# A change to a kernel

A Trainium2 kernel in raw Bass. Each change is traced through the code before it is run; then its result is given, and at the end why.

## The inputs

From the reference program:

~~~python
D_MODEL = 1024
BATCH = 1
SEQ = 512
DEPTH = 1
N_MIXERS = 3
NORM_EPS = 1e-6
RW_HEAD = 64
RW_HEADS = D_MODEL // RW_HEAD
RW_WIDTH = RW_HEADS * RW_HEAD
RW_DECAY_RANK = 64
RW_AAA_RANK = 64
RW_VRES_RANK = 32
RW_GN_EPS = 64e-5
SSD_EXPAND = 2
SSD_WIDTH = SSD_EXPAND * D_MODEL
SSD_HEAD = 64
SSD_HEADS = SSD_WIDTH // SSD_HEAD
SSD_GROUPS = 8
SSD_STATE = 128
SSD_CONV = 4
SSD_CHUNK = 128
SSD_CONV_DIM = SSD_WIDTH + 2 * SSD_GROUPS * SSD_STATE
SB_HEAD = 64
SB_HEADS = D_MODEL // SB_HEAD
SB_WIDTH = SB_HEADS * SB_HEAD
SB_BLOCK = 128
SB_SCALE = 1.0 / math.sqrt(SB_HEAD)
CTX_LEN = 256
GRID_W = 64
F_WIDTH = D_MODEL // 2
F_GROUPS = 4
F_GROUP_DIM = F_WIDTH // F_GROUPS
HEAD_DIM = 64
NA_WIDTH = D_MODEL - F_WIDTH
NA_HEADS = NA_WIDTH // HEAD_DIM
MIX_WIDTH = F_WIDTH + NA_WIDTH
IN_COLS = 2 * F_WIDTH + 4 * NA_WIDTH
WIN_ROWS_MAX = 8
WIN_COLS = 16
EPS = 1e-6
NEG_INF = -1e30
_drawn_inputs = setup_inputs
def setup_inputs(seed=0):
    out = dict(first_inputs(seed))
    for name, value in second_inputs(seed + 1).items():
        if name != "x":
            out[name + "_2"] = value
    return out
def setup_inputs(seed=0):
    import zlib
    import numpy as np
    out = dict(_drawn_inputs(seed))
    spreads = {}
    factors = {'l0_w_up': 5.234,
     'l0_k_k': 3.035,
     'l0_gn_b': 8.0,
     'norm_g_2': 7.303,
     'b_ada_2': 3.648,
     'q_norm_g_2': 8.0,
     'k_norm_g_2': 8.0,
     'rel_bias_2': 46.808}
    for name, (base, spread) in spreads.items():
        noise = np.random.default_rng([zlib.crc32(name.encode()), seed]).standard_normal(out[name].shape)
        drawn = base * np.exp(spread * noise) if base else spread * noise
        out[name] = __import__('jax').numpy.asarray(drawn.astype(out[name].dtype))
    for name, factor in factors.items():
        out[name] = (out[name] * factor).astype(out[name].dtype)
    return out
~~~

## The kernel

This version passes the check below. Parts that the changes do not touch are left out, as marked.

~~~python
import math
from contextlib import ExitStack
import numpy as np
import concourse.bass as bass
from concourse import mybir
T, D, P = 512, 1024, 128
KT, NT = D // P, T // P
PAIRS, HEADS, HD = 8, 16, 64
BLK = 16
LEVELS = 2
CH, NE = 64, T // 64
BATCHES, UNITS = 4, 16
ORDER = [(e, hb) for hb in range(2) for e in range(3)] + [(e, hb) for e in range(3, NE) for hb in range(2)]
GROUPS = len(ORDER)
PLACE = {eh: g for g, eh in enumerate(ORDER)}
DONE_BY = [max(PLACE[e, hb] for e in (2 * j, 2 * j + 1) for hb in range(2)) + 1 for j in range(NT)]
CTX, NAH, GW, GH = 256, 8, 64, 8
# ... lines 18 to 45 left out
        at, w = CONST[name]
# ... lines 47 to 69 left out
    at = np.concatenate([np.arange(GH, GH + 252), np.arange(1, 4), [0]])
# ... lines 71 to 75 left out
def rwkv_then_grid_block(nc, x, vecs, consts, dft_t, near, w_in, w_up, a_up, w_out,
# ... lines 77 to 79 left out
    MUL, ADD, SUB, MAX = ALU.mult, ALU.add, ALU.subtract, ALU.max
    stack = ExitStack()
    with stack:
        def sem(name):
            return stack.enter_context(nc.semaphore(name))
        END, SMALL_W = 53208, 652
        arena_byte = (nc.sbuf_base + 31) // 32 * 32
        arena = stack.enter_context(nc.sbuf_tensor("arena", [P, END], f32))
        banks = [stack.enter_context(nc.psum_tensor(f"bank{b}", [P, 512], f32)) for b in range(8)]
# ... lines 89 to 115 left out
        ident, heads1, gram_mask = con("ident"), con("heads"), con("gram")
# ... lines 117 to 131 left out
        CST = small(8)
# ... lines 133 to 140 left out
        roomA = Room(base, END)
# ... lines 142 to 156 left out
        as_mix = lambda at: arena[:, at:at + 4096].rearrange("p (c t) -> p c t", c=KT)
        MIXES = [None, None, XI[1], as_mix(v_at), XI[0], DX]
        XHI, XLO = [{m: [rounded(f"{n}{m}_{c}", at + c * T, T) for c in range(KT)] for m, at in places}
# ... lines 160 to 163 left out
        b1 = roomA.at
        LOW = roomA.take(512)
        UPS = roomA.take(1024)
        side = [slice(HD * i, HD * i + HD) for i in range(2)]
        SIGW, CSUM, E2, KMOD = [roomA.take(512) for _ in range(4)]
        SQ2 = [roomA.take(512) for _ in range(2)]
        root_b = roomA.take(520)
        ROOT = [roomA.take(512), root_b[:, 0:512]]
        E1 = root_b.rearrange("p (e t) -> p e t", e=NE)
        RKT = [ROOT[0], SQ2[1]]
# ... lines 174 to 189 stand in the diff
        RH = roomB2.take(256).rearrange("p (c n) -> p c n", c=4)
        SAV = roomB2.take(1024).rearrange("p (g c h n) -> p g c h n", g=2, c=4, h=2)
        ST = roomB2.take(512).rearrange("p (c n) -> p c n", c=PAIRS)
        STMP = roomB2.take(256).rearrange("p (c n) -> p c n", c=4)
        YL_ = roomB2.take(LEVELS * 256)
        YL = YL_.rearrange("p (l c n) -> p l c n", l=LEVELS, c=4)
        yt3 = roomB2.take(3072)
        YT = [yt3[:, 1024 * i:1024 * i + 1024] for i in range(3)] + [arena[:, xi0 + 2048:xi0 + 3072]]
        YG = [y.rearrange("p (c t) -> p c t", c=KT) for y in YT]
        Z_BANKS, SA_BANK, RHS_BANK, Y_BANK, MODS_BANK = (banks[0], banks[2]), banks[1], banks[6], banks[7], 3
        z_out = [b[:, 0:P].rearrange("p (c n) -> p c n", c=4) for b in Z_BANKS]
        corners = [[b[:, P * w + P:P * w + 2 * P].rearrange("p (c n) -> p c n", c=4) for w in range(2)] for b in Z_BANKS]
        rhs_out, y_out = [b[:, 0:256].rearrange("p (c n) -> p c n", c=4) for b in (RHS_BANK, Y_BANK)]
        sa_out, s_out = [SA_BANK[:, a:a + 256].rearrange("p (c n) -> p c n", c=4) for a in (0, 256)]
        dlo = Room(base, base + 16384)
        XNP = dlo.take(KT * PADT).rearrange("p (c t) -> p c t", c=KT)
        MIX = XNP[:, :, 0:T]
# ... lines 207 to 255 left out
        bank_full = [sem(f"bank_full{b}") for b in range(8)]
        bank_free = [sem(f"bank_free{b}") for b in range(8)]
        weights_here = [sem(f"weights_here{s}") for s in range(3)]
        consts_rest = sem("consts_rest")
        consts_here, ups_here, x_again, ctx_here, rel_here, wx_here = [
            sem(n) for n in ("consts_here", "ups_here", "x_again", "ctx_here", "rel_here", "wx_here")]
# ... lines 262 to 268 stand in the diff
        k_scaled, k_squared = sem("k_scaled"), sem("k_squared")
        csum_ready, decays_ready, kmod_ready, rk_ready, kappa_ready, bonus_done = [
            sem(n) for n in ("csum_ready", "decays_ready", "kmod_ready", "rk_ready", "kappa_ready",
                             "bonus_done")]
        xn_rounded, xn_split, weights_split_d = sem("xn_rounded"), sem("xn_split"), sem("weights_split_d")
        mx_rounded, mx_split, mx_split_d, w2_rounded, w2_split = [
            sem(n) for n in ("mx_rounded", "mx_split", "mx_split_d", "w2_rounded", "w2_split")]
        weights_rounded, weights_split, mix_rough, mix_rounded = [
# ... lines 277 to 283 stand in the diff
        mods_block, pv_done, sums_inverted = sem("mods_block"), sem("pv_done"), sem("sums_inverted")
        sums_spread = sem("sums_spread")
        mods_copied = sem("mods_copied")
        z_ready, y_ready, x_grown, x_added = [[sem(f"{n}{l}") for l in range(LEVELS)] for n in
                                              ("z_ready", "y_ready", "x_grown", "x_added")]
        rhs_ready, values_made, rhs_copied, sa_ready, sa_copied, v_beside, y_made, s_made, s_updated, y_copied = [
            sem(n) for n in ("rhs_ready", "values_made", "rhs_copied", "sa_ready", "sa_copied", "v_beside", "y_made", "s_made",
                             "s_updated", "y_copied")]
        centred, gn_squared, gn_sums, gn_root, y_normed, bv_ready, y_gated = [
            sem(n) for n in ("centred", "gn_squared", "gn_sums", "gn_root", "y_normed", "bv_ready", "y_gated")]
        n2_root, cn_root, cn_ready, xn_ready, mods_ready, pads_ready, gdiag_ready = [
            sem(n) for n in ("n2_root", "cn_root", "cn_ready", "xn_ready", "mods_ready", "pads_ready", "gdiag_ready")]
        qk_squared, qk_done = sem("qk_squared"), sem("qk_done")
        gate2_tanh, bm_ready, masked, out_ready, folded, sines_out = [
            sem(n) for n in ("gate2_tanh", "bm_ready", "masked", "out_ready", "folded", "sines_out")]
# ... lines 299 to 304 left out
        split_g = len(stream)
# ... lines 306 to 320 left out
        class Steps:
            def __init__(self, eng, s):
                self.eng, self.s, self.n = eng, s, 0
# ... lines 324 to 326 left out
            def wait(self):
                self.eng.wait_ge(self.s, self.n)
# ... lines 329 to 331 left out
        where, uses = {}, [0] * 8
        block_key = {}
        def arrived(eng, key):
            b, n = where[key]
            eng.wait_ge(bank_full[b], n)
            return banks[b]
        def free(ins, key):
            ins.then_inc(bank_free[where[key][0]], 1)
# ... lines 340 to 349 stand in the diff
        def halves2(ap, b, s):
            v = ap.rearrange("p u (m s b) -> p u m s b", s=2, b=b)
            return v[:, :, :, s, :]
# ... lines 353 to 363 left out
        MODS_BY = {g: {} for g in range(-1, GROUPS + 5)}
# ... lines 365 to 369 left out
        def _(pe):
            mm = nc.tensor.matmul
# ... lines 372 to 377 left out
            def out_bank(key, b):
                if uses[b]:
                    pe.wait_ge(bank_free[b], uses[b])
                uses[b] += 1
                where[key] = (b, uses[b])
                return banks[b]
            turn = [0]
            def next_bank(key, n=6):
                turn[0] = (turn[0] + 1) % n
                return out_bank(key, turn[0])
            def full(ins, key):
                ins.then_inc(bank_full[where[key][0]], 1)
                block_key[taken[0] - 1] = key
            def split_weights():
                if taken[0] in SPLIT_A:
                    pe.wait_ge(weights_split, SPLIT_A.index(taken[0]) + 1)
                else:
                    pe.wait_ge(weights_split_d, SPLIT_D.index(taken[0]) + 1)
                weights()
                i = (taken[0] - 1) % 3
                return WLO[i], WHI[i]
            def split_product(o, w_lo, w_hi, x_lo, x_hi, k):
                wk = slice(k * P, (k + 1) * P)
                mm(o[:, :], w_hi[:, wk], x_hi, start=(k == 0), stop=False)
                mm(o[:, :], w_hi[:, wk], x_lo, start=False, stop=False)
                return mm(o[:, :], w_lo[:, wk], x_hi, start=False, stop=(k == KT - 1))
# ... lines 404 to 431 left out
            for m, name in ((2, "k"), (3, "r")):
                for c in range(KT):
                    lo, hi = split_weights()
                    o = next_bank((name, c))
                    for k in range(KT):
                        if c == 0:
                            pe.wait_ge(mixed, KT * (m - 2) + k + 1)
# ... lines 439 to 453 left out
            def bonus(c):
# ... lines 455 to 473 left out
            for c in range(KT):
                o = [next_bank((name, c)) for name in ("w", "a")]
                for s, name in ((0, "w"), (1, "a")):
                    mm(o[s][:, :], UPS[side[s], c * P:(c + 1) * P], LOW[side[s], :], start=True, stop=True)\
# ... lines 478 to 480 left out
                pe.wait_ge(mixed, KT * 3)
                b, h = divmod(c, 2)
                o = next_bank(("v", b, h))
                for i in range(2):
# ... lines 485 to 487 left out
                    if c and i == 0:
                        bonus(c - 1)
                full(last, ("v", b, h))
                if c == 0:
                    turn_norm(KT - 1)
                if c >= 1:
# ... lines 494 to 508 stand in the diff
                o = [out_bank(("gram", g, h), 4 + h) for h in range(2)]
                for i in range(4):
                    c = 4 * hb + i
                    for s in range(2):
                        for h in range(2):
                            src = (AB, KB)[s]
                            last = mm(o[h][side[h ^ s], i * P:(i + 1) * P], src[side[h], c, at], AR[side[h], :, c, at],
                                      start=True, stop=True, skip_group_check=True)
                            if i == 3 and s == 1:
                                last.then_inc(bank_full[4 + h], 1)
            def turned(g):
                e, hb = ORDER[g]
                at = slice(e * CH, (e + 1) * CH)
                o = [out_bank(("turn", g, h), 4 + h) for h in range(2)]
                for i in range(4):
                    for s in range(2):
                        for h in range(2):
                            src = (AB, KB)[s]
                            last = mm(o[h][side[h ^ s], i * CH:(i + 1) * CH], src[side[h], 4 * hb + i, at],
                                      ident[side[h], side[h]], start=True, stop=True, skip_group_check=True)
                            if i == 3 and s == 1:
                                last.then_inc(bank_full[4 + h], 1)
            def off_product(g, l):
                if l == 0:
                    pe.wait_ge(expanded, g + 1)
                    for h in range(2):
                        stored(pe, ("gram", g, h))
                else:
                    pe.wait_ge(x_added[l - 1], g + 1)
                if g:
# ... lines 539 to 546 stand in the diff
                    if l == 0 and g >= 2:
                        rhs_values(g - 2, i)
            def grow(g, l):
# ... lines 550 to 556 stand in the diff
                        last = mm(corners[l][1][side[h], i, :], y, halves(xt, BLK << l, 1), start=True, stop=True,
                                  skip_group_check=True)
# ... lines 559 to 569 stand in the diff
                    last.then_inc(values_made if e else rhs_ready, 1)
            def from_state(g):
                e, hb = ORDER[g]
                if e == 0:
                    return
                at = slice(e * CH, (e + 1) * CH)
                pe.wait_ge(s_updated, PLACE[e - 1, hb] + 1)
                pe.wait_ge(values_made, sum(ORDER[i][0] > 0 for i in range(g + 1)))
                for i in range(4):
                    c = 4 * hb + i
                    for h in range(2):
                        last = mm(rhs_out[side[h], i, :], AR[side[h], 0, c, at], ST[side[h], c, :], start=False,
                                  stop=True, skip_group_check=True)
                last.then_inc(rhs_ready, 1)
            def scan_sa(g):
                e, hb = ORDER[g]
                at = slice(e * CH, (e + 1) * CH)
                pe.wait_ge(rhs_copied, g + 1)
                pe.wait_ge(x_added[LEVELS - 1], g + 1)
# ... lines 589 to 598 stand in the diff
                    if e:
                        for h in range(2):
                            mm(y_out[side[1 - h], i, :], AR[side[h], 1, c, at], ST[side[h], c, :], start=(i == 0),
                               stop=False, skip_group_check=True)
            def scan_out(g):
                e, hb = ORDER[g]
                pe.wait_ge(sa_copied, 2 * (g + 1))
                pe.wait_ge(v_beside, 2 * (g + 1))
                if e == 0:
# ... lines 608 to 614 stand in the diff
                    for h in range(2):
                        stored(pe, ("turn", g, h))
                    for i in range(4):
                        for h in range(2):
                            last = mm(s_out[side[h], i, :], BK[:, g % 3, h, i, :], SAV[:, g % 2, i, h, :], start=True,
                                      stop=True, skip_group_check=True)
                    last.then_inc(s_made, 1)
            def modulation(n):
                w = weights()
                if n == 0:
                    out_bank("mods", MODS_BANK)
                for r in range(2):
                    for q in range(4):
                        k = 2 * q + r
                        last = mm(banks[MODS_BANK][32 * q:32 * q + 32, 0:256], SILC[:, k, :], w[:, k, :], start=(r == 0),
# ... lines 630 to 632 left out
            def turn_mods(n):
# ... lines 634 to 638 left out
                if n == 11:
                    last.then_inc(bank_full[MODS_BANK], 1)
            def turn_y(j, piece):
# ... lines 642 to 646 left out
                o = out_bank((name, j, h), 3) if j < NT - 1 else next_bank((name, j, h))
                ov = o.rearrange("p (a k e t) -> p a k e t", a=2, k=2, e=2)
                for a in range(2):
                    for e in range(2):
                        first = (h * 512 + e * 256 if src is YT[j] else e * 512 + h * 256) + a * P
                        last = nc.tensor.transpose(ov[:, a, :, e, :], src[:, first:first + P], ident)
                last.then_inc(bank_full[where[name, j, h][0]], 1)
            def mods_here(g, k):
                n = MODS_BY[g].get(k)
                if n is None:
                    return
                if n:
# ... lines 659 to 668 stand in the diff
                now, nxt, old = 0 <= g < GROUPS, g + 1 < GROUPS, 0 < g <= GROUPS
                if nxt:
                    off_product(g + 1, 0)
# ... lines 672 to 676 left out
                if 0 <= g - 2 < GROUPS:
                    scan_out(g - 2)
                if old:
# ... lines 680 to 692 stand in the diff
                mods_here(g, 1)
                mods_here(g, 2)
                if 9 <= g < 17:
# ... lines 696 to 700 left out
            def project_y(t, h):
# ... lines 702 to 705 left out
                o = next_bank(("o", t, h))
# ... lines 707 to 741 left out
            def xn_output(name, c):
                lo, hi = split_weights()
# ... lines 744 to 904 left out
            for nb in range(4):
                weights()
                slot = (taken[0] - 1) % 3
                for th in range(2):
                    o = next_bank(("z", nb, th))
# ... lines 910 to 913 left out
                    for i in range(2):
                        at = slice((2 * th + i) * P, (2 * th + i + 1) * P)
                        for k in (4, 5, 6, 7, 0, 1, 2, 3):
# ... lines 917 to 920 left out
                            mm(oi, MXHI[k][:, at], W2HI[nb][:, wk], start=(k == 4), stop=False)
                            mm(oi, MXHI[k][:, at], W2LO[slot][:, wk], start=False, stop=False)
                            last = mm(oi, MXLO[k][:, at], W2HI[nb][:, wk], start=False, stop=(k == 3))
                    full(last, ("z", nb, th))
# ... lines 925 to 931 stand in the diff
                            first = (4 * b + 2 * q + s) * P * BLK * BLK + h * 2 * T * BLK
                            src = bass.AP(inv_dram.tensor, first, [[BLK, CH], [CH * BLK, 2 * NE], [1, BLK]])
                            dst = XST[side[h], b, s, q * 2:q * 2 + 2].rearrange("p c e n -> p (c e) n")
                            sp.dma_start(dst, src).then_inc(inv_back[b], 16)
            x_t = x.rearrange("(t p) n -> p t n", p=P)
            for t in range(NT):
                sp.dma_start(V[:, t, :], x_t[:, t, :]).then_inc(x_here[t], 16)
# ... lines 939 to 945 stand in the diff
                    if isinstance(key, int):
                        sp.wait_ge(mods_block, key)
                    else:
                        arrived(sp, key)
                sp.dma_start(block_view(n), src).then_inc(weights_here[n % 3], 16)
                if n == 2:
                    sp.dma_start(UPS[side[0], :], w_up).then_inc(ups_here, 16)
                    sp.dma_start(UPS[side[1], :], a_up).then_inc(ups_here, 16)
                if n == 43:
                    sp.wait_ge(y_made, GROUPS)
                    sp.dma_start(XR, x_t).then_inc(x_again, 16)
                    sp.dma_start(WX, cols(w_out, 768, 256)[0]).then_inc(wx_here, 16)
                    sp.wait_ge(y_gated, 2 * NT)
                    sp.dma_start(CX, ctx_x.rearrange("(t p) n -> p t n", p=P)).then_inc(ctx_here, 16)
                if n == 46:
                    sp.dma_start(NEAR, near).then_inc(rel_here, 16)
                    for cl in range(16):
                        src = bass.AP(rel_bias.tensor, RBPAD + 7 - cl, [[31, GH], [RB + 2 * RBPAD, NAH], [1, RBW]])
                        sp.dma_start(REL[cl * GH:(cl + 1) * GH, :], src).then_inc(rel_here, 16)
            for i in range(8):
                nb, th = divmod(i, 2)
                sp.wait_ge(out_ready, i + 1)
                sp.dma_start(out.rearrange("(t p) n -> p t n", p=P)[:, 2 * th:2 * th + 2, 256 * nb:256 * nb + 256],
                             OUTB[i % 4]).then_inc(out_stored[i % 4], 16)
            for s in out_stored:
                sp.wait_ge(s, 32)
        @block.scalar
        def _(act):
# ... lines 974 to 991 left out
            for t in (2, 3):
                act.wait_ge(x_here[t], 16)
                A(V[:, t, :], V[:, t, :], ACT.Copy, scale=rstd[:, t:t + 1]).then_inc(x_scaled, 1)
# ... lines 995 to 998 left out
            def round_weights(i):
                n = (SPLIT_A + SPLIT_D)[i]
                act.wait_ge(weights_here[n % 3], 16 * (n // 3 + 1))
                A(WHI[n % 3][:, :], WR[n % 3][:, 0:1024], ACT.Copy).then_inc(weights_rounded, 1)
            def round_mix(m, c):
                act.wait_ge(mix_rough, KT * nth_split[m] + c + 1)
                A(XHI[m][c][:, :], MIXES[m][:, c, :], ACT.Copy).then_inc(mix_rounded, 1)
# ... lines 1006 to 1033 left out
            for c in range(KT):
# ... lines 1035 to 1040 left out
                free(A(AR[:, 1, c, :], arrived(act, ("r", c))[:, :], ACT.Copy), ("r", c))
                free(A(KINV[c % 2], arrived(act, ("kss", c))[:, 0:2 * NT], ACT.Sqrt), ("kss", c))
            spread_norm(KT - 1)
            def copy_l(c):
                for h in range(2):
# ... lines 1046 to 1049 left out
                    free(A(LTS[h], o[:, :], ACT.Copy), ("lt", c, h))
                    stored(act, ("lt", c, h))
                    dst = bass.AP(lt_dram.tensor, at * NT * P * (P + 1), [[P, P], [P * (P + 1), NT], [1, P]])
                    act.dma_start(dst, LTS[h].rearrange("p (j t) -> p j t", j=NT)).then_inc(lt_out[h], 16)
            def fetch_blocks(q):
                for h in range(2):
                    act.wait_ge(lt_out[h], 32 * (q + 1))
                src = bass.AP(lt_dram.tensor, q * UNITS * P * (P + 1), [[BLK * (P + 1), P], [P, BLK], [1, BLK]])
                act.dma_start(LTB[q // 2][:, q % 2], src).then_inc(lt_back[q // 2], 16)
# ... lines 1059 to 1065 stand in the diff
                    act.wait_ge(csum_ready, c)
                free(A(SIGW, o[:, :], ACT.Tanh, scale=0.5, bias=half_vec("w0", c)), ("w", c))
                free(A(AB[:, c, :], arrived(act, ("a", c))[:, :], ACT.Tanh, scale=0.5, bias=half_vec("a0", c)), ("a", c))
                if c:
                    act.wait_ge(kappa_ready, c)
# ... lines 1071 to 1074 left out
                A(E1[:, :, 1:CH + 1], csum, ACT.Exp, scale=-KAPPA)
# ... lines 1076 to 1080 left out
                vh = VC[side[1 - b // 2], 4 * h:4 * h + 4, b % 2 * 256:b % 2 * 256 + 256]
                for s in range(2):
                    ins = A(vh.rearrange("p (i s) n -> p i s n", s=2)[:, :, s, :],
# ... lines 1084 to 1091 stand in the diff
                    round_weights(2 * KT + c - 6)
            copy_l(KT - 1)
            def take_gate(c):
# ... lines 1095 to 1098 left out
            for c in range(KT):
                if c + 2 < KT:
                    round_weights(2 * KT + c + 2)
                take_gate(c)
# ... lines 1103 to 1113 stand in the diff
                    o = arrived(act, ("turn", g, h))
                    free(A(BK[:, g % 3, h], o[:, 0:256].rearrange("p (c n) -> p c n", c=4), ACT.Copy), ("turn", g, h))
            def copy_rhs(g):
                act.wait_ge(rhs_ready, g + 1)
                A(RH, rhs_out, ACT.Copy).then_inc(rhs_copied, 1)
            def copy_sa(g):
                act.wait_ge(sa_ready, g + 1)
                for h in range(2):
                    A(SAV[side[h], g % 2, :, h, :], sa_out[side[h]], ACT.Copy).then_inc(sa_copied, 1)
            def copy_y(g):
# ... lines 1124 to 1126 left out
                A(YT[e // 2][:, at:at + 256].rearrange("p (c n) -> p c n", c=4), y_out, ACT.Copy).then_inc(y_copied, 1)
            def copy_mods(g, k):
                n = MODS_BY[g].get(k, 12)
                if n < 12:
                    act.wait_ge(mods_block, n + 1)
                    A(MROW, banks[MODS_BANK][:, 0:256], ACT.Copy).then_inc(mods_copied, 1)
# ... lines 1133 to 1178 left out
            def take_x1(t):
                for h in range(2):
                    o = arrived(act, ("xT", t, h))
                    for i in range(4):
                        c = 4 * h + i
                        dst = XNP[:, c, HD:HD + T].rearrange("p (col r) -> p r col", r=GH)[:, 2 * t:2 * t + 2, :]
# ... lines 1185 to 1221 left out
            def round_xn():
                stored(act, ("xT", 3, 1))
                for c in range(KT):
                    A(XNHI[c][:, :], XNP[:, c, HD:HD + T], ACT.Copy).then_inc(xn_rounded, 1)
# ... lines 1226 to 1266 left out
            def round_mx(c):
                A(MXHI[c][:, :], MIX[:, c, :], ACT.Copy).then_inc(mx_rounded, 1)
            def round_w2(i):
                n = len(stream) - 4 + i
                act.wait_ge(weights_here[n % 3], 16 * (n // 3 + 1))
                A(W2HI[i][:, :], WR[n % 3], ACT.Copy).then_inc(w2_rounded, 1)
# ... lines 1273 to 1276 left out
            for g in range(4):
                A(SINES[:, g, 1:T // 2], arrived(act, ("yf", g))[:, T // 2 + 1:T], ACT.Copy).then_inc(sines_out, 1)
# ... lines 1279 to 1291 left out
        def _(dve):
# ... lines 1293 to 1297 left out
            for t in (1, 3):
                dve.wait_ge(x_here[t], 16)
                x2 = V[:, t, :].rearrange("p (a b) -> p a b", a=2)
                nc.vector.tensor_tensor_reduce(out=XI[1][:, 2 * t:2 * t + 2, :], in0=x2, in1=x2, scale=1.0, scalar=0.0,
                                               op0=MUL, op1=ADD, accum_out=ssq[:, t:t + 1]).then_inc(x_summed, 1)
# ... lines 1303 to 1305 left out
            TS(NKA, VECS[:, VEC["k_a"]:VEC["k_a"] + KT], -0.5, 1.0, MUL, ADD).then_inc(vectors_ready, 1)
# ... lines 1307 to 1312 left out
            def mix(m, c):
                ins = STT(MIXES[m][:, c, :], DX[:, c, :], vec("mu_" + "wakrvg"[m], c), HT[:, c, 1:T + 1], MUL, ADD)
                ins.then_inc(mix_rough if m in XHI else mixed, 1)
            def split_mix(m, c):
                dve.wait_ge(mix_rounded, KT * nth_split[m] + c + 1)
                TT(XLO[m][c][:, :], MIXES[m][:, c, :], XHI[m][c][:, :].bitcast(f32), SUB).then_inc(mixed, 1)
# ... lines 1319 to 1342 left out
            def norm_k(c):
                free(TT(AR[:, 0, c, :], AR[:, 0, c, :], arrived(dve, ("kn", c))[:, :], MUL), ("kn", c))
# ... lines 1345 to 1350 left out
                    norm_k(c - 1)
            def gate(cc):
                dve.wait_ge(gate_tanh, cc + 1)
# ... lines 1354 to 1375 stand in the diff
                own.own(nc.vector.tensor_tensor_scan(CSUM, con("reset"), SIGW, 0.0, MUL, ADD))
                if c:
                    dve.wait_ge(decays_ready, c)
                own.own(nc.vector.tensor_copy(MID[:, 0:NE], csum[:, :, CH // 2 - 1]))
                TT(csum, csum, MID[:, 0:NE].unsqueeze(2).broadcast_to([P, NE, CH]), SUB).then_inc(csum_ready, 1)
                dve.wait_ge(kmod_ready, c + 1)
                stored(dve, ("kn", KT - 1 if c == KT - 1 else KT - 2))
                own.did(STT(AB[:, c, :], AB[:, c, :], 1.0, AR[:, 0, c, :], ADD, MUL))
# ... lines 1384 to 1391 left out
                STT(a8, a8, -1.0, E1[:, :, 0:CH], MUL, MUL).then_inc(ab_ready, 1)
                own.did(TT(F[:, c, 0:NE - 1], E1[:, 0:NE - 1, CH], MID[:, NE + 1:2 * NE], MUL))
                r8 = AR[:, 1, c, :].rearrange("p (e t) -> p e t", e=NE)
                own.did(TT(r8, r8, E1[:, :, 1:CH + 1], MUL))
                TT(KB[:, c, :], KB[:, c, :], E2, MUL).then_inc(kappa_ready, 1)
                if c == 0:
# ... lines 1398 to 1418 stand in the diff
                m = con("level")[:, l * CH // 2:(l + 1) * CH // 2].rearrange("p (m b) -> p m b", b=b)
                z = z_out[l].rearrange("p c (m b) -> p c m b", b=b)
                TT(halves2(YL[:, l], b, 0), z, m.unsqueeze(1).broadcast_to([P, 4, CH // 2 // b, b]), MUL)\
                    .then_inc(y_ready[l], 1)
            def add_x(g, l):
# ... lines 1424 to 1430 stand in the diff
                e, hb = ORDER[g]
                if e == NE - 1:
                    return
                dve.wait_ge(s_made, g + 1)
                st = ST[:, 4 * hb:4 * hb + 4, :]
                f = F[:, 4 * hb:4 * hb + 4, e].unsqueeze(2).broadcast_to([P, 4, HD])
                if e == 0:
                    TT(st, s_out, f, MUL).then_inc(s_updated, 1)
                else:
                    own.own(TT(STMP, s_out, st, ADD))
                    TT(st, STMP, f, MUL).then_inc(s_updated, 1)
            arrived(dve, "bonus")
            dve.wait_ge(y_zeroed, 1)
            def centre(j):
                dve.wait_ge(y_copied, DONE_BY[j])
                own.own(nc.vector.tensor_reduce(stat(0, j), heads_of(YT[j]), AX.X, ADD))
# ... lines 1447 to 1455 left out
            def take_mods():
                o = arrived(dve, "mods")
                b2 = VECS[:, VEC["b_shift"]:VEC["b_shift"] + 24].unsqueeze(2).broadcast_to([P, 24, 2])
                free(TT(MODS, o[:, 256:304].rearrange("p (c k) -> p c k", k=2), b2, ADD), "mods")
                stored(dve, "mods")
                own.own(TS(GSC, MODS[:, 8:16, :], 1.0, None, ADD))
                TT(GSC, GSC, VECS[:, VEC["norm2"]:VEC["norm2"] + 8].unsqueeze(2).broadcast_to([P, 8, 2]), MUL)\
                    .then_inc(mods_ready, 1)
            stat = lambda i, j: GST[:, 64 * i + 16 * j:64 * i + 16 * j + 16]
            bc = lambda a: a.unsqueeze(2).broadcast_to([P, HEADS, HD])
            heads_of = lambda a: a.rearrange("p (h n) -> p h n", n=HD)
            for g in range(-1, GROUPS + 5):
                now, nxt, old = 0 <= g < GROUPS, g + 1 < GROUPS, 0 < g <= GROUPS
# ... lines 1469 to 1472 left out
                if 0 <= g - 2 < GROUPS:
                    update(g - 2)
                if nxt:
# ... lines 1476 to 1482 stand in the diff
                    take_mods()
                if 9 <= g < 17 and g % 2 == 0:
                    finish_y((g - 1) // 4 - 2, (g - 1) % 4 // 2)
# ... lines 1486 to 1491 left out
                if g >= 7 and g % 4 == 3:
                    dve.wait_ge(gn_squared, j + 1)
                    nc.vector.tensor_reduce(stat(1, j), heads_of(SQ), AX.X, ADD).then_inc(gn_sums, 1)
# ... lines 1495 to 1609 left out
            def gate_out(qt):
# ... lines 1611 to 1613 left out
                dst = MIX[:, 4:8, :].rearrange("p c (r col) -> p c col r", r=GH)[:, :, 16 * qt:16 * qt + 16, :]
# ... lines 1615 to 1645 left out
            for h in range(2):
                TT(GDIAG[h].rearrange("p (c n) -> p c n", c=4), ident.unsqueeze(1).broadcast_to([P, 4, P]),
                   MODS[:, 16 + 4 * h:20 + 4 * h, 0:1].broadcast_to([P, 4, P]), MUL).then_inc(gdiag_ready, 1)
# ... lines 1649 to 1672 left out
        def _(pool):
# ... lines 1674 to 1682 left out
            for m in range(2):
                at = slice(64 * m, 64 * m + 64)
                mu = VECS[:, VEC["mu_" + "wa"[m]]:VEC["mu_" + "wa"[m]] + KT].unsqueeze(2).broadcast_to([P, KT, 64])
                TT(WMU[:, :, at], block_view(0)[:, :, at], mu, MUL).then_inc(low_scaled, 1)
            for i in range(2 * KT):
                split_w(i)
            pool.wait_ge(vectors_ready, 1)
            pool.wait_ge(consts_rest, 16)
# ... lines 1691 to 1697 stand in the diff
                if e == 0:
                    pool.wait_ge(inv_back[hb], 128)
# ... lines 1700 to 1706 stand in the diff
                e, hb = ORDER[g]
                if g >= 2:
                    pool.wait_ge(s_made, g - 1)
                pool.wait_ge(expanded, min(g + 3, GROUPS))
                for h in range(2):
                    k = side[1 - h]
                    if h:
                        pool.wait_ge(v_beside, 2 * g + 1)
                    nc.gpsimd.tensor_copy(SAV[k, g % 2, :, h, :], VC[k, e, hb * 256:hb * 256 + 256]
                                          .rearrange("p (c n) -> p c n", c=4)).then_inc(v_beside, 1)
                pool.wait_ge(v_beside, 2 * g + 2)
            def bonus_v(j):
                pool.wait_ge(y_made, DONE_BY[j])
# ... lines 1720 to 1730 stand in the diff
                    expand(g + 2)
                values_beside(g)
                if g >= 6 and g % 4 == 2:
# ... lines 1734 to 1743 left out
            for v in range(3):
                for h in range(NAH):
                    r = REL[:, h * RBW:h * RBW + 1]
                    bias = bass.AP(r.tensor, r.offset + 7 * 31, [list(r.ap[0]), [1, 32], [-31, GH]])
                    ins = TT(BM[:, v, h, :].rearrange("p (a b) -> p a b", b=GH), bias, near_v[:, v], ADD)
# ... lines 1749 to 1768 left out
            for i in range(8):
# ... lines 1770 to 1774 left out
                TT(OUTB[i % 4], OUTB[i % 4], X1[:, 2 * th:2 * th + 2, at], ADD).then_inc(out_ready, 1)
_OUT = (1, T, D)
def kernel(**inputs):
# ... lines 1778 to 1785 left out
    mixed = np.arange(D).reshape(PAIRS // 2, 2, 2, HD)[:, :, ::-1].transpose(0, 2, 1, 3).reshape(-1)
# ... lines 1787 to 1809 left out
    lt_dram = nc.dram_tensor("lt_dram", (HEADS * NT * (P + 1), P), mybir.dt.float32, kind="Internal").ap()
# ... lines 1811 to 1814 left out
~~~

## The check

Each version is built for the chip and then run in the instruction-level simulator with its race detector on. The run must end, and the outputs must be finite and agree with the reference within bounds. A version can fail by a data race, a semaphore race, a deadlock, NaN or inf, wrong values, a read of memory that it has not written, or a refusal by the build. The simulator fills memory that was never written with NaN and refuses most reads of bytes that still belong to an earlier tile.

## Change 1, to the kernel above

~~~diff
--- before.py
+++ after.py
@@ -174,16 +174,21 @@
         KNORM = [ROOT[c % 2] for c in range(KT - 1)] + [SQ2[0]]
         KINV = [small(2 * NT) for _ in range(2)]
         xi0 = b0 + 4096
+        lts_at = roomA.at
         LTS = [roomA.take(512) for _ in range(2)]
         ltb = roomA.take(1024)
         XST = arena[:, xi0:xi0 + 2048].rearrange("p (b s c e n) -> p b s c e n", b=2, s=2, c=4, e=NE)
         LTB = [a.rearrange("p (q a b) -> p q a b", q=2, a=BLK) for a in (ltb[:, 0:512], ltb[:, 512:1024])]
-        XO = arena[:, xi0 + 2560:xi0 + 3584].rearrange("p (q s a b) -> p q s a b", q=2, s=2, a=BLK)
-        XTMP = arena[:, xi0 + 3584:xi0 + 4096]
+        gt_at = xi0 + 4096
+        XO = [arena[:, at:at + 1024].rearrange("p (q s a b) -> p q s a b", q=2, s=2, a=BLK) for at in (gt_at + 3072, xi0 + 2560)]
+        XTMP = [arena[:, at:at + 512] for at in (gt_at + 2560, xi0 + 3584)]
         SQ = arena[:, xi0 + 3072:xi0 + 4096]
         GM = [arena[:, at:at + 1024].rearrange("p (h c n) -> p h c n", h=2, c=4)
               for at in (b0, b0 + 1024, b0 + 2048, b0 + 3072)]
         XS = arena[:, ht_at:ht_at + 2048].rearrange("p (g s c n) -> p g s c n", g=4, s=2, c=4)
+        XSG = [ROOT[0].rearrange("p (s c n) -> p s c n", s=2, c=4)] + [XS[:, g % 4] for g in range(1, GROUPS)]
+        GMG = [arena[:, at:at + 1024].rearrange("p (h c n) -> p h c n", h=2, c=4) for at in (lts_at, lts_at + 1024)] +\
+            [GM[g % 4] for g in range(2, GROUPS)]
         MROW = arena[:, ht_at + 2048:ht_at + 2304]
         roomB2 = Room(b1, END)
         BK = roomB2.take(1536).rearrange("p (g h c n) -> p g h c n", g=3, h=2, c=4)
@@ -262,7 +267,6 @@
         x_here = [sem(f"x_here{t}") for t in range(NT)]
         out_stored = [sem(f"out_stored{i}") for i in range(4)]
         act_steps, dve_steps, pool_steps = sem("act_steps"), sem("dve_steps"), sem("pool_steps")
-        act_phase, dve_phase, pool_phase = sem("act_phase"), sem("dve_phase"), sem("pool_phase")
         k_inverse, k_spread = sem("k_inverse"), sem("k_spread")
         x_summed, x_rooted, dx_ready, low_scaled = [sem(n) for n in ("x_summed", "x_rooted", "dx_ready", "low_scaled")]
         x_squared, x_scaled, mixed = sem("x_squared"), sem("x_scaled"), sem("mixed")
@@ -277,7 +281,7 @@
             sem(n) for n in ("weights_rounded", "weights_split", "mix_rough", "mix_rounded")]
         vectors_ready, gate_tanh, c_tanh = [sem(n) for n in ("vectors_ready", "gate_tanh", "c_tanh")]
         y_zeroed, ab_ready, inverted, expanded = [sem(n) for n in ("y_zeroed", "ab_ready", "inverted", "expanded")]
-        inv_out = sem("inv_out")
+        inv_out = [sem(f"inv_out{b}") for b in range(2)]
         lt_back = [sem(f"lt_back{b}") for b in range(2)]
         lt_out = [sem(f"lt_out{i}") for i in range(2)]
         inv_back = [sem(f"inv_back{b}") for b in range(2)]
@@ -340,10 +344,6 @@
         def stored(eng, key):
             b, n = where[key]
             eng.wait_ge(bank_free[b], n)
-        def others_done(eng, n, mine):
-            for s in (act_phase, dve_phase, pool_phase):
-                if s is not mine:
-                    eng.wait_ge(s, n)
         def halves(ap, b, s):
             v = ap.rearrange("p (m s b) -> p m s b", s=2, b=b)
             return v[:, :, s, :]
@@ -494,15 +494,6 @@
                     first_l(c - 1)
             bonus(KT - 1)
             first_l(KT - 1)
-            for c in range(KT):
-                lo, hi = split_weights()
-                o = next_bank(("g", c))
-                for k in range(KT):
-                    if c == 0:
-                        pe.wait_ge(mixed, KT * 3 + k + 1)
-                    last = split_product(o, lo, hi, XLO[5][k][:, :], XHI[5][k][:, :], k)
-                full(last, ("g", c))
-            pe.wait_ge(kappa_ready, KT)
             def gram(g):
                 e, hb = ORDER[g]
                 at = slice(e * CH, (e + 1) * CH)
@@ -539,8 +530,8 @@
                     pe.wait_ge(x_added[l], g)
                 for i in range(4):
                     for h in range(2):
-                        last = mm(z_out[l][side[h], i, :], GM[g % 4][side[h], h, i, 0:CH],
-                                  halves(XS[side[h], g % 4, 0, i, :], BLK << l, 0), start=True, stop=True,
+                        last = mm(z_out[l][side[h], i, :], GMG[g][side[h], h, i, 0:CH],
+                                  halves(XSG[g][side[h], 0, i, :], BLK << l, 0), start=True, stop=True,
                                   skip_group_check=True)
                         if i == 3 and h == 1:
                             last.then_inc(z_ready[l], 1)
@@ -550,7 +541,7 @@
                 pe.wait_ge(y_ready[l], g + 1)
                 for i in range(4):
                     for h in range(2):
-                        xt, y = XS[side[h], g % 4, 1, i, :], YL[side[h], l, i, :]
+                        xt, y = XSG[g][side[h], 1, i, :], YL[side[h], l, i, :]
                         if l < LEVELS - 1:
                             mm(corners[l][0][side[h], i, :], xt, halves(y, BLK << l, 0), start=True, stop=True,
                                skip_group_check=True)
@@ -559,11 +550,11 @@
                 last.then_inc(x_grown[l], 1)
             def rhs_values(g, i):
                 e, hb = ORDER[g]
-                if i == 0 and g:
-                    pe.wait_ge(rhs_copied, g)
+                if i == 0:
+                    pe.wait_ge(rhs_copied, g) if g else stored(pe, ("g", 6))
                 for h in range(2):
                     k = side[1 - h]
-                    last = mm(rhs_out[side[h], i, :], GM[g % 4][k, h, i, 0:CH],
+                    last = mm(rhs_out[side[h], i, :], GMG[g][k, h, i, 0:CH],
                               VC[k, e, (4 * hb + i) * HD:(4 * hb + i + 1) * HD], start=(i == 0), stop=(e == 0),
                               skip_group_check=True)
                 if i == 3:
@@ -589,10 +580,12 @@
                 if g:
                     pe.wait_ge(s_updated, min(g, GROUPS - 2))
                     pe.wait_ge(y_copied, g)
+                else:
+                    stored(pe, ("g", 7))
                 for i in range(4):
                     c = 4 * hb + i
                     for h in range(2):
-                        last = mm(sa_out[side[h], i, :], XS[side[h], g % 4, 1, i, :], RH[side[h], i, :], start=True,
+                        last = mm(sa_out[side[h], i, :], XSG[g][side[h], 1, i, :], RH[side[h], i, :], start=True,
                                   stop=True, skip_group_check=True)
                         if i == 3 and h == 1:
                             last.then_inc(sa_ready, 1)
@@ -608,7 +601,7 @@
                     pe.wait_ge(y_copied, g)
                 for i in range(4):
                     for h in range(2):
-                        last = mm(y_out[side[1 - h], i, :], GM[g % 4][:, h, i, CH:P], SAV[:, g % 2, i, h, :],
+                        last = mm(y_out[side[1 - h], i, :], GMG[g][:, h, i, CH:P], SAV[:, g % 2, i, h, :],
                                   start=(e == 0 and i == 0), stop=True, skip_group_check=True)
                 last.then_inc(y_made, 1)
                 if e < NE - 1:
@@ -659,10 +652,20 @@
                     turn_mods(n - 1)
                 if n < 12:
                     modulation(n)
-            gram(0)
-            mods_here(-1, 0)
+            for c in range(KT):
+                lo, hi = split_weights()
+                o = next_bank(("g", c)) if c < 6 else out_bank(("g", c), (6, 1)[c - 6])
+                for k in range(KT):
+                    if c == 0:
+                        pe.wait_ge(mixed, KT * 3 + k + 1)
+                    last = split_product(o, lo, hi, XLO[5][k][:, :], XHI[5][k][:, :], k)
+                full(last, ("g", c))
+                if c == 5:
+                    pe.wait_ge(kappa_ready, KT)
+                if c in (5, 6):
+                    gram(c - 5)
             for b in range(8):
-                if b not in (4, 5, MODS_BANK) and uses[b]:
+                if b not in (1, 4, 5, 6, MODS_BANK) and uses[b]:
                     pe.wait_ge(bank_free[b], uses[b])
             pe.wait_ge(y_zeroed, 1)
             for g in range(-1, GROUPS + 5):
@@ -680,13 +683,12 @@
                     from_state(g - 1)
                 if nxt:
                     turned(g + 1)
-                if g >= 0:
-                    mods_here(g, 0)
+                mods_here(g, 0)
                 if nxt:
                     grow(g + 1, 0)
                 if now:
                     grow(g, 1)
-                if g + 2 < GROUPS:
+                if 0 <= g < GROUPS - 2:
                     gram(g + 2)
                 if old:
                     scan_sa(g - 1)
@@ -925,7 +927,7 @@
         @block.sync
         def _(sp):
             def fetch_inverse(b):
-                sp.wait_ge(inv_out, 16 * (b + 1))
+                sp.wait_ge(inv_out[b], 16)
                 for q in range(2):
                     for s in range(2):
                         for h in range(2):
@@ -939,7 +941,7 @@
             for n, (src, k, w) in enumerate(stream):
                 if n == split_g + KT:
                     fetch_inverse(0)
-                if n == split_g + KT + 3:
+                if n == split_g + KT + 1:
                     fetch_inverse(1)
                 if n >= 3:
                     key = block_key[n - 3]
@@ -1059,7 +1061,7 @@
             def store_inverse(b):
                 act.wait_ge(inverted, b + 1)
                 dst = bass.AP(inv_dram.tensor, b * 4 * P * BLK * BLK, [[BLK * BLK, P], [P * BLK * BLK, 4], [1, BLK * BLK]])
-                act.dma_start(dst, XO.rearrange("p q s a b -> p (q s) (a b)")).then_inc(inv_out, 16)
+                act.dma_start(dst, XO[b].rearrange("p q s a b -> p (q s) (a b)")).then_inc(inv_out[b], 16)
             for c in range(KT):
                 o = arrived(act, ("w", c))
                 if c:
@@ -1084,8 +1086,8 @@
                             o[side[s], :].rearrange("p (i n) -> p i n", i=2), ACT.Copy)
                 free(ins, ("v", b, h))
                 round_mix(5, c)
-                if c in (5, 6):
-                    fetch_blocks(c - 5)
+                if c in (4, 5):
+                    fetch_blocks(c - 4)
                 if c >= 1:
                     copy_l(c - 1)
                 if c >= 6:
@@ -1103,11 +1105,8 @@
                 if c == 0:
                     for q in (2, 3):
                         fetch_blocks(q)
-                if c == 3:
-                    store_inverse(0)
-            A(CST[:, 0:1], CST[:, 4:5], ACT.Copy).then_inc(act_phase, 1)
-            store_inverse(1)
-            others_done(act, 1, act_phase)
+                if c in (1, 4):
+                    store_inverse(c // 4)
             arrived(act, "bonus")
             def copy_turned(g):
                 for h in range(2):
@@ -1354,22 +1353,22 @@
                 free(STT(GT[:, cc, :], SQ2[cc % 2], 1.0, arrived(dve, ("g", cc))[:, :], ADD, MUL), ("g", cc))
             PARTS = [(1, 5), (5, 8), (8, 11), (11, 13), (13, 15), (15, 16)]
             def solve(b, part):
-                xo = XO[:, :, 0]
+                xo = XO[b][:, :, 0]
                 if part == 0:
-                    if b:
-                        dve.wait_ge(inv_out, 16 * b)
                     own.own(nc.vector.memset(xo, 0.0))
                     own.did(nc.vector.memset(xo.rearrange("p q a b -> p q (a b)")[:, :, 0:BLK * BLK:BLK + 1], 1.0))
                     dve.wait_ge(lt_back[b], 32)
                     own.wait()
                 for i in range(*PARTS[part]):
-                    tmp = XTMP[:, 0:2 * i * i].rearrange("p (q k j) -> p q k j", q=2, k=i)
+                    tmp = XTMP[b][:, 0:2 * i * i].rearrange("p (q k j) -> p q k j", q=2, k=i)
                     own.own(TT(tmp, xo[:, :, 0:i, 0:i].rearrange("p q j k -> p q k j"),
                                LTB[b][:, :, 0:i, i].unsqueeze(2).broadcast_to([P, 2, i, i]), MUL))
                     own.own(nc.vector.tensor_reduce(xo[:, :, i, 0:i], tmp, AX.X, ADD))
                 if part == 5:
-                    nc.vector.tensor_copy(XO[:, :, 1], xo.rearrange("p q a b -> p q b a")).then_inc(inverted, 1)
+                    nc.vector.tensor_copy(XO[b][:, :, 1], xo.rearrange("p q a b -> p q b a")).then_inc(inverted, 1)
             for c in range(KT):
+                if c >= 6:
+                    solve(0, c - 6)
                 stored(dve, ("w", c))
                 own.own(TS(SIGW, SIGW, 0.5, 0.5, MUL, ADD))
                 csum = CSUM.rearrange("p (e t) -> p e t", e=NE)
@@ -1398,21 +1397,25 @@
                     norm_k(KT - 1)
                 split_mix(5, c)
             arrived(dve, ("v", 3, 1))
-            for b in range(2):
-                for part in range(6):
-                    solve(b, part)
-                    if part in (1, 2, 4):
-                        gate(3 * b + (1, 2, 4).index(part))
             def mask_gram(g, h):
                 o = arrived(dve, ("gram", g, h)).rearrange("p (c n) -> p c n", c=4)
-                free(TT(GM[g % 4][:, h], o, gram_mask.unsqueeze(1).broadcast_to([P, 4, 2 * CH]), MUL), ("gram", g, h))
-            for h in range(2):
-                mask_gram(0, h)
-            gate(6)
-            gate(7)
+                free(TT(GMG[g][:, h], o, gram_mask.unsqueeze(1).broadcast_to([P, 4, 2 * CH]), MUL), ("gram", g, h))
             free(nc.vector.tensor_copy(BON, arrived(dve, "bonus")[:, 0:64]), "bonus")
-            nc.vector.tensor_copy(CST[:, 1:2], CST[:, 5:6]).then_inc(dve_phase, 1)
-            others_done(dve, 1, dve_phase)
+            for part in range(2, 5):
+                solve(0, part)
+            gate(0)
+            solve(0, 5)
+            gate(1)
+            for i in range(3):
+                solve(1, 2 * i)
+                solve(1, 2 * i + 1)
+                gate(2 + i)
+            gate(5)
+            dve.wait_ge(inv_out[0], 16)
+            for i in range(2):
+                for h in range(2):
+                    mask_gram(i, h)
+                gate(6 + i)
             def mask_z(g, l):
                 dve.wait_ge(z_ready[l], g + 1)
                 b = BLK << l
@@ -1424,7 +1427,7 @@
                 dve.wait_ge(x_grown[l], g + 1)
                 b = BLK << l
                 for w in range(0 if l < LEVELS - 1 else 1, 2):
-                    x = halves2(XS[:, g % 4, w], b, w)
+                    x = halves2(XSG[g][:, w], b, w)
                     ins = TT(x, x, corners[l][w].rearrange("p c (m b) -> p c m b", b=b), ADD)
                 ins.then_inc(x_added[l], 1)
             def update(g):
@@ -1476,7 +1479,7 @@
                     add_x(g + 1, 0)
                 if now:
                     add_x(g, 1)
-                if g + 2 < GROUPS:
+                if 0 <= g < GROUPS - 2:
                     for h in range(2):
                         mask_gram(g + 2, h)
                 if g == 8:
@@ -1691,7 +1694,6 @@
             for c in range(KT):
                 split_w(2 * KT + c)
             pool.wait_ge(kappa_ready, KT)
-            TT(CST[:, 3:4], CST[:, 6:7], CST[:, 6:7], ADD).then_inc(pool_phase, 1)
             blocks = con("blocks").rearrange("p (m n) -> p m n", n=BLK).unsqueeze(1)
             def expand(g):
                 e, hb = ORDER[g]
@@ -1700,7 +1702,7 @@
                 if g >= 4:
                     pool.wait_ge(sa_ready, g - 3)
                 x = XST[:, hb, :, :, e, :].rearrange("p s c n -> p (s c) n")
-                TT(XS[:, g % 4].rearrange("p s c (m n) -> p (s c) m n", n=BLK),
+                TT(XSG[g].rearrange("p s c (m n) -> p (s c) m n", n=BLK),
                    x.unsqueeze(2).broadcast_to([P, 8, CH // BLK, BLK]),
                    blocks.broadcast_to([P, 8, CH // BLK, BLK]), MUL).then_inc(expanded, 1)
             def values_beside(g):
@@ -1720,11 +1722,11 @@
                 v = V[:, j, :].rearrange("p (h n) -> p h n", n=HD)
                 TT(v, v, BON[:, 16 * j:16 * j + 16].unsqueeze(2).broadcast_to([P, HEADS, HD]), MUL).then_inc(bv_ready, 1)
                 pool.wait_ge(bv_ready, j + 1)
+            arrived(pool, "bonus")
+            expand(0)
+            stored(pool, ("g", 6))
+            nc.gpsimd.memset(YL, 0.0).then_inc(y_zeroed, 1)
             arrived(pool, ("g", KT - 1))
-            expand(0)
-            others_done(pool, 1, pool_phase)
-            arrived(pool, "bonus")
-            nc.gpsimd.memset(YL, 0.0).then_inc(y_zeroed, 1)
             expand(1)
             for g in range(GROUPS):
                 if g + 2 < GROUPS:
~~~

### Trace

1. Hunks in order.
 - Layout: `XO`/`XTMP` become pairs, set 0 at `gt_at+3072` and `gt_at+2560`. `XSG[0]` is `ROOT[0]`; `GMG[0]`, `GMG[1]` lie over `LTS` and `ltb`.
 - Semaphores: the three phase semaphores and `others_done` go; `inv_out` becomes a pair.
 - PE: the `g` products move below the helpers, c=6 in bank 6 and c=7 in bank 1. `gram(0)`, `gram(1)` follow c=5 and c=6. `rhs_values(0)` and `scan_sa(0)` gain `stored` waits, the pre-loop wait skips banks 1 and 6, `mods_here(-1,0)` moves into the loop, and the in-loop `gram` needs g>=0.
 - SP: `fetch_inverse(1)` moves to `split_g+KT+1`.
 - ACT: `fetch_blocks` at c=4,5; `store_inverse` at c=1,4; barrier gone.
 - DVE: `solve(0,0..1)` at c=6,7 of the decay loop; gates, solves and masks reordered; barrier gone.
 - Pool: `expand(0)` writes `XSG[0]` after `bonus`; the `YL` memset waits for `("g",6)`.

2. Offsets from b1. `LOW`, `UPS` 0–1536; `SIGW`, `CSUM`, `E2`, `KMOD` 1536–3584; `SQ2` 3584–4608; `root_b` 4608–5128; `ROOT[0]` 5128–5640; `LTS` 5640–6664; `ltb` 6664–7688. Second life: `BK` 0–1536, `RH` to 1792, `SAV` to 2816, `ST` to 3328, `STMP` to 3584, `YL` 3584–4096, `yt3` 4096–7168. No new room is taken, so space does not grow.

3. Does the memset of `YL` hit `SQ2[0]` while a gate uses it? The even gates use it, the last being `gate(6)`. `gate` frees ("g",6) on the instruction that reads `SQ2[0]`, and Pool waits `stored(pool, ("g", 6))`. ACT's write is ahead through `gate_tanh`. Closed.

4. Does `expand(0)` overwrite a live `ROOT[0]`? It holds `KNORM` and `RKT[0]`. Pool waits `kappa_ready` 8 and `arrived(pool, "bonus")`, so the products reading `RKT[0]` are complete. Input: `inv_back[0]` reaches 8 × 16 = 128. Closed.

5. Is `LTS` or `LTB` still moving when masks write `GMG[0]`, `GMG[1]`? `fetch_blocks(3)` waits `lt_out[h]` ≥ 128, which is all eight copies. `solve(1,0)` then waits `lt_back[1]` ≥ 32. Masks follow `solve(1,5)` on DVE, so LTS stores and LTB loads have landed, and DVE has waited for each of LTB's readers through `own.own`. Closed.

6. Do the `YT` writes reach `GMG[0]`, `GMG[1]` or `XSG[0]` early? `YT[1]` (5120–6144) is first written by `copy_y(2)`, as ORDER[2] is (2,0). `y_made` 3 follows `scan_out(0)` and `scan_out(1)` on PE, the last readers of groups 0 and 1. `YT[2]` starts at e=4, group 8. `YT[0]` overlaps `SQ2[1]`, used by `gate(7)`; `copy_y(0)` lies behind `scan_sa(0)`, which waits `stored(pe, ("g", 7))`. Closed.

7. What did the removed barrier protect besides? `BK` over `LOW`/`UPS`: ACT writes after a turn's bank_full, behind the PE readers. `RH`, `SAV`, `ST` over `SIGW`, `CSUM`, `E2`, `KMOD`: PE and Pool wait `kappa_ready` 8, and the last increment is on the TT reading `E2`, after the scan. `XS` and `GM` slots for groups 1 on and 2 on come after g7: Pool waits `arrived(pool, ("g", KT - 1))`, and DVE has run `gate(7)`. Closed for the printed users.

8. `XO[0]` against `GT`, if GT starts at `gt_at` with 512 words per c: `XTMP[0]` is c=5 and `XO[0]` is c=6,7. `gate(5)` follows `solve(0,5)` on DVE, where `own.own` waits for each use of `XTMP[0]`. `gate(6)` follows `dve.wait_ge(inv_out[0], 16)`, so the store DMA has read XO[0]. What occupied that area at DVE's c=6, before ("v",3,1) arrives, stands in left-out lines (`XI`, `DX`, `places`). Set 1 keeps the old place and still runs after `arrived(dve, ("v", 3, 1))`. The early set-0 write stays unproved.

9. `fetch_blocks` at c=4: `copy_l(0..2)` are issued, 48 ≥ 32. At c=5: `copy_l(0..3)`, 64 ≥ 64. Each q covers 16 units, four heads, two c. DVE at c=6 waits `lt_back[0]` 32, both issued by ACT c=5, which needs only earlier kappas. No cycle.

10. Gate order. ACT c=1 waits `inverted` 1 after `take_gate(1)`; DVE needs only tanh 1 for `gate(0)` before `solve(0,5)`. ACT c=4 does `take_gate(4)`, then waits `inverted` 2, for which DVE needs gates 0 to 3. Weight rounding runs two ahead, so g5, g6, g7 are rounded at ACT c=3, 4, 5. No cycle.

11. Banks 4 and 5. g0–g5 take all six rotating banks; `gram(0)` waits their frees, which DVE gives by `gate(5)` before the first mask. PE: gram0, g6, gram1, g7; DVE: mask0, `gate(6)`, mask1, `gate(7)`. `gram(1)` waits mask0's frees; g7 waits bank 1's earlier gate. `turned(0)` waits mask1; from `turned(1)`, `gram(2)` on the old alternation resumes. `mask_gram(g+2)` carries the same g>=0 condition. Closed.

12. Banks 1 and 6 without the pre-loop wait. First rhs write is `rhs_values(0,0)` from `off_product(2,0)`, after `stored(pe, ("g", 6))`; `from_state` is later. First bank 1 write is `scan_sa(0)` after ("g",7); `s_out` comes later. Collisions are avoided by DVE's frees. `block_key` for c=6,7 comes from `full`, so SP's `arrived` works; rhs and sa do not touch bank_full. The rotation is now two banks behind at the later `next_bank` calls; the printed one in `turn_y(3)` needs all of y, after the scans. Closed as printed.

13. SP. `fetch_inverse(0)` precedes block split_g+8's waits and needs `inv_out[0]`, which depends on g0 only. `fetch_inverse(1)` at split_g+9 needs `inverted` 2, depending on gates up to 3, whose weights are long loaded. PE blocks on `expanded` 1 for group 0, then on the modulation weights; SP supplies both. Modulation still takes its blocks after g's eight, so the stream order holds. Separate `inv_out` semaphores each get one DMA, so no shared-count hazard; the Trainium skill's DMA page says only the full 16 means landed, and every wait is for 16.

14. `YT[3]` and `SQ` over `XO[1]`: used from later groups, behind `expand(3)`'s wait for `inv_back[1]`, whose DMAs follow `inv_out[1]`. Closed.

15. No fault follows from the printed lines. The riskiest new access is the set-0 solve in the GT area; its end is closed by `dve.wait_ge(inv_out[0], 16)`, while its start rests on unseen layout. The next is `GMG[0]`, `GMG[1]` over `LTS`/`LTB`, closed by the `lt_back[1]` wait. The forecast is a pass, with a race or wrong values over the early GT write as the remaining risk.

Verdict before the run: it passes the check (chance of passing: 79 in 100).

### Result

The version passed the check. It also gave the right result on a Trainium2 chip.

## Why change 1 passed

A near version failed with a semaphore race:

~~~text
SemaphoreRace: SP (I-5904) waits for semaphore $176 inv_out >= 16, which can be met by Activation (I-6495) (incremented it to 16) and also by Activation (I-6512) (incremented it to 32): on hardware the wait may pass after either.
~~~

From that version to this one:

~~~diff
--- before.py
+++ after.py
@@ -268,5 +268,4 @@
         out_stored = [sem(f"out_stored{i}") for i in range(4)]
         act_steps, dve_steps, pool_steps = sem("act_steps"), sem("dve_steps"), sem("pool_steps")
-        act_phase, dve_phase, pool_phase = sem("act_phase"), sem("dve_phase"), sem("pool_phase")
         k_inverse, k_spread = sem("k_inverse"), sem("k_spread")
         x_summed, x_rooted, dx_ready, low_scaled = [sem(n) for n in ("x_summed", "x_rooted", "dx_ready", "low_scaled")]
@@ -283,5 +282,5 @@
         vectors_ready, gate_tanh, c_tanh = [sem(n) for n in ("vectors_ready", "gate_tanh", "c_tanh")]
         y_zeroed, ab_ready, inverted, expanded = [sem(n) for n in ("y_zeroed", "ab_ready", "inverted", "expanded")]
-        inv_out = sem("inv_out")
+        inv_out = [sem(f"inv_out{b}") for b in range(2)]
         lt_back = [sem(f"lt_back{b}") for b in range(2)]
         lt_out = [sem(f"lt_out{i}") for i in range(2)]
@@ -346,8 +345,4 @@
             b, n = where[key]
             eng.wait_ge(bank_free[b], n)
-        def others_done(eng, n, mine):
-            for s in (act_phase, dve_phase, pool_phase):
-                if s is not mine:
-                    eng.wait_ge(s, n)
         def halves(ap, b, s):
             v = ap.rearrange("p (m s b) -> p m s b", s=2, b=b)
@@ -933,5 +928,5 @@
         def _(sp):
             def fetch_inverse(b):
-                sp.wait_ge(inv_out, 16 * (b + 1))
+                sp.wait_ge(inv_out[b], 16)
                 for q in range(2):
                     for s in range(2):
@@ -1067,5 +1062,5 @@
                 act.wait_ge(inverted, b + 1)
                 dst = bass.AP(inv_dram.tensor, b * 4 * P * BLK * BLK, [[BLK * BLK, P], [P * BLK * BLK, 4], [1, BLK * BLK]])
-                act.dma_start(dst, XO[b].rearrange("p q s a b -> p (q s) (a b)")).then_inc(inv_out, 16)
+                act.dma_start(dst, XO[b].rearrange("p q s a b -> p (q s) (a b)")).then_inc(inv_out[b], 16)
             for c in range(KT):
                 o = arrived(act, ("w", c))
@@ -1417,5 +1412,5 @@
                 gate(2 + i)
             gate(5)
-            dve.wait_ge(inv_out, 16)
+            dve.wait_ge(inv_out[0], 16)
             for i in range(2):
                 for h in range(2):
~~~

The riskiest point is the pair of inverse stores. In the kernel before the change, both halves shared `XO`, and `dve.wait_ge(inv_out, 16 * b)` kept `solve(1, 0)`, and so the second store, behind completion of the first. The change gives each half its own `XO[b]` and drops that wait, so the second `act.dma_start` may be issued while the first is still in flight.

The near version kept one `inv_out`. Its message names SP's wait for 16 as one that Activation I-6495 (to 16) or I-6512 (to 32) can meet. These are likely `store_inverse(0)` and `store_inverse(1)`, and the wait is likely that of `fetch_inverse(0)`.

The passing version makes `inv_out = [sem(f"inv_out{b}") for b in range(2)]`. `store_inverse(b)` increments only its own member by 16, and both `sp.wait_ge(inv_out[b], 16)` and `dve.wait_ge(inv_out[0], 16)` count one DMA.

The deciding rule is in the message, and the Trainium skill's DMA page agrees: with two DMAs in flight on one semaphore, early engine increments of the later one can fill the count. On a chip the near version could fetch an unfinished inverse, or let `gate(6)` overwrite `XO[0]` while it is being stored (not run).

The trace in hindsight. The forecast was right. Step 13 decided it: "Separate `inv_out` semaphores each get one DMA", though it did not say that removing DVE's wait makes the split necessary.

Step 9, "which needs only earlier kappas", is false: ACT at c=5 also waits `csum_ready` 5, the arrivals of w, a and v, `mix_rough`, and `lt_out` 64. Step 10, "DVE needs only tanh 1", is false: `gate(0)` also waits `arrived(dve, ("g", cc))`, and `arrived(dve, "bonus")` stands before it. Step 13, "which depends on g0 only", is false: ACT issues `store_inverse(0)` at c=1, after `take_gate(1)` and after `round_weights(2 * KT + c + 2)`, which waits for the weights of g3; `fetch_inverse(1)` likewise lies behind `take_gate(4)`. Those weight blocks stand before `split_g + KT` in the stream, so no cycle follows. Step 12, "the printed one in `turn_y(3)`", passes over the printed `next_bank` calls for `("o", t, h)` and `("z", nb, th)`.

Step 8 left the early set-0 write open on left-out lines; the race detector found none. Step 7 covered printed users, and steps 3 and 6 leaned on the left-out parts of `take_gate` and `copy_y`. The chip run gave the right result.

To carry over. When a shared buffer is split in two and the wait that kept its two DMAs apart is dropped, check whether those DMAs still share a completion semaphore on which some wait counts only the first; if the second's increments are ordered neither after that wait nor after the first's increments, give each its own.
